# A change to a kernel

A Trainium2 kernel in Tile. Each change is traced through the code before it is run; then its result is given, and at the end why.

## The inputs

From the reference program:

~~~python
D_MODEL = 1024
BATCH = 1
SEQ = 512
DEPTH = 1
ATTN_HEADS = 8
ATTN_KV_HEADS = 2
ATTN_GROUP = ATTN_HEADS // ATTN_KV_HEADS
ATTN_HEAD_DIM = 64
ATTN_WIDTH = ATTN_HEADS * ATTN_HEAD_DIM
KV_WIDTH = ATTN_KV_HEADS * ATTN_HEAD_DIM
WINDOW = 128
ATTN_BLOCK = 128
HGRN_HEADS = 4
HGRN_DK = 128
HGRN_DV = 128
HGRN_WIDTH = HGRN_HEADS * HGRN_DK
HGRN_V_WIDTH = HGRN_HEADS * HGRN_DV
HGRN_CHUNK = 32
N_BRANCHES = 2
IN_WIDTH = ATTN_WIDTH + 2 * KV_WIDTH + 2 * HGRN_WIDTH + 2 * HGRN_V_WIDTH + N_BRANCHES * D_MODEL
PEER_HEADS = 8
PEER_N_KEYS = 128
PEER_N_EXPERTS = PEER_N_KEYS * PEER_N_KEYS
PEER_KEY_DIM = 128
PEER_TOPK = 16
PEER_TOKEN_BLOCK = 128
EPS = 1e-6
MASK_VALUE = -1e30
NSA_HEADS = 8
NSA_KV_GROUPS = 2
NSA_HPG = NSA_HEADS // NSA_KV_GROUPS
NSA_HEAD_DIM = 64
NSA_WIDTH = NSA_HEADS * NSA_HEAD_DIM
NSA_KV_WIDTH = NSA_KV_GROUPS * NSA_HEAD_DIM
CMP_BLOCK = 32
CMP_STRIDE = 16
CMP_HIDDEN = 128
SLC_BLOCK = 64
SLC_TOPK = 16
WINDOW_2 = 512
N_BRANCH = 3
MLA_HEADS = 8
def setup_inputs(seed=0):
    out = dict(first_inputs(seed))
    for name, value in second_inputs(seed + 1).items():
        if name != "x":
            out[name + "_2"] = value
    return out
def setup_inputs(seed=0):
    import zlib
    import numpy as np
    out = dict(_drawn_inputs(seed))
    spreads = {}
    factors = {'hgrn_lb_logits': 4.482,
     'hgrn_norm_g': 3.29,
     'norm_final_g': 2.875,
     'ada_b_2': 8.0,
     'norm_g_2': 8.0,
     'cmp_pos_2': 8.0,
     'cmp_k_w1_2': 6.258,
     'cmp_k_w2_2': 5.691,
     'q_norm_g_2': 8.0,
     'w_q_up_2': 2.933,
     'kv_norm_g_2': 8.0,
     'final_norm_g_2': 2.843}
    for name, (base, spread) in spreads.items():
        noise = np.random.default_rng([zlib.crc32(name.encode()), seed]).standard_normal(out[name].shape)
        drawn = base * np.exp(spread * noise) if base else spread * noise
        out[name] = __import__('jax').numpy.asarray(drawn.astype(out[name].dtype))
    for name, factor in factors.items():
        out[name] = (out[name] * factor).astype(out[name].dtype)
    return out
~~~

## The kernel

This version passes the check below. Parts that the changes do not touch are left out, as marked.

~~~python
import itertools
import math
from contextlib import ExitStack
import numpy as np
import concourse.bass as bass
import concourse.tile as tile
from concourse import mybir
from concourse._compat import with_exitstack
F32 = mybir.dt.float32
F32R = mybir.dt.float32r
BF = mybir.dt.bfloat16
I32 = mybir.dt.int32
# ... lines 13 to 17 left out
S = 512
# ... lines 19 to 25 left out
class Base:
# ... lines 27 to 31 left out
        self.flip, self.slot, self.slots = 0, -1, []
    def loads(self, ctx, bufs):
        self.wp = ctx.enter_context(self.tc.tile_pool(name="wp", bufs=bufs, reuse_waits="tile"))
    def splits(self, ctx, bufs, side=None):
        pool = ctx.enter_context(self.tc.tile_pool(name="pp", bufs=bufs, reuse_waits="tile", side=side))
# ... lines 37 to 49 left out
    def split(self, hi, lo, src, engine=None):
        self.nc.scalar.activation(hi, src, AF.Copy)
        (engine or self.nc.vector).tensor_tensor(lo, src, hi.bitcast(F32), op=OP.subtract)
# ... lines 53 to 55 left out
        raw = self.wp.tile([128, 1024], F32, name="raw")
        self.nc.sync.dma_start(raw[:, :n], src)
        return raw
    def parts(self, raw, n=1024, engine=None):
        self.slot = (self.slot + 1) % len(self.slots)
        pool = self.slots[self.slot]
        hi = pool.tile([128, 1024], F32R, name="whi")
        lo = pool.tile([128, 1024], F32R, name="wlo")
        self.split(hi[:, :n], lo[:, :n], raw[:, :n], engine)
        return hi, lo
    def stream(self, srcs, ahead):
        def steps():
            raws, at, nxt = [], 0, None
            for i in range(len(srcs) + 1):
                while at < min(len(srcs), i + ahead):
                    raws.append(self.fetch(*srcs[at]))
                    at += 1
# ... lines 73 to 116 left out
    def turn_half(self, h, y, tt, half, bank="tp"):
# ... lines 118 to 121 left out
        ks, ts = slice(half * 4, half * 4 + 4), slice(tt * 128, (tt + 1) * 128)
        p = p.rearrange("p (k t) -> p k t", k=4)
        self.split(h[0][:, ks, ts], h[1][:, ks, ts], p)
# ... lines 125 to 136 left out
HG_H, CH = 4, 32
def weave_us(main, fill):
    due = 0.0
    for us in main:
        due += us
        while due > 0:
            c = next(fill, None)
# ... lines 144 to 147 left out
def weave(main, fill, per):
    due = 0.0
    for cost in main:
        due += cost
        while due >= per:
            due -= per
            next(fill, None)
def block1(K):
    nc, tc, A = K.nc, K.tc, K.A
    x_v = A["x"].rearrange("(t p) d -> p t d", p=128)
    with ExitStack() as bctx:
# ... lines 159 to 164 left out
        with tc.manual_schedule(), tc.tile_pool(name="nrm", bufs=1, reuse_waits="tile") as T0:
# ... lines 166 to 187 left out
            rows = [K.bank() for _ in range(2)]
# ... lines 189 to 202 left out
            for tt in range(NT + 2):
# ... lines 204 to 212 left out
                if tt in (3, 4):
                    first.append(K.parts(raw.pop(0), engine=nc.gpsimd))
        P = bctx.enter_context(tc.tile_pool(name="b1", bufs=1))
# ... lines 216 to 238 left out
        def to_tok(pool, dst, p):
# ... lines 240 to 242 left out
            for tt in range(NT):
                ts = slice(tt * 128, (tt + 1) * 128)
                nc.tensor.transpose(p[:, ts], f[:, ts], K.ident)
            K.copy(dst, p.rearrange("p (a b) -> p a b", b=128))
        vh = P.tile([128, HG_H, NT, 128], F32, name="vh")
# ... lines 248 to 250 left out
        def fill_hgrn():
# ... lines 252 to 256 left out
            for hh in range(HG_H):
                to_tok(P, vh[:, hh], col_f())
                yield
            for hh in range(HG_H):
                K.copy(hgs[:, hh], col_f())
                yield
        actx = ExitStack()
        Q = actx.enter_context(tc.tile_pool(name="attn", bufs=1, reuse_waits="tile"))
        qT = Q.tile([128, 4, S], F32, name="qT")
        kT = Q.tile([128, S], F32, name="kT")
        av = Q.tile([128, NT, 128], F32, name="av")
        K.copy(kT, col_f())
        to_tok(P, av, col_f())
        for j in range(4):
            K.copy(qT[:, j], col_f())
        ya = [P.tile([128, 4, S], F32R, name="y_hi"), P.tile([128, 4, S], F32R, name="y_lo")]
        negm = P.tile([128, NT, 8], F32, name="negm")
        sums = P.tile([128, NT, 8], F32, name="sums")
        yo = Q.tile([128, NT, 512], F32, name="yo")
        class Pair:
            def __init__(self, tt, j, o):
                self.tt, self.j, self.o = tt, j, o
                self.k0 = max(tt - 1, 0)
                self.n = (tt + 1 - self.k0) * 128
                self.heads = [(i, j + 4 * i, slice(i * 64, (i + 1) * 64)) for i in range(2)]
            def scores(self):
                tt, n = self.tt, self.n
                sc = [K.bank("sc")[:, :n] for _ in range(2)]
                for i, hh, ps_ in self.heads:
                    nc.tensor.matmul(sc[i], qT[ps_, self.j, tt * 128:(tt + 1) * 128],
                                     kT[ps_, self.k0 * 128:(tt + 1) * 128], start=True, stop=False)
                for i, hh, ps_ in self.heads:
                    nc.tensor.matmul(sc[i], K.identb, abias[:, hh, 256 - n:], start=False, stop=True)
                m = Q.tile([128, 2], F32, name="sm_m", bufs=3)
                for i, hh, ps_ in self.heads:
                    nc.vector.tensor_reduce(m[:, i:i + 1], sc[i], axis=AX.X, op=OP.max)
                    nc.vector.tensor_scalar(m[:, i:i + 1], m[:, i:i + 1], 0.125, sinks[:, hh:hh + 1], op0=OP.mult, op1=OP.max)
                    nc.vector.tensor_scalar(negm[:, tt, hh:hh + 1], m[:, i:i + 1], -1.0, None, op0=OP.mult)
                self.p = [Q.tile([128, 256], F32, name="sm_p", bufs=2) for _ in range(2)]
                for i, hh, ps_ in self.heads:
                    nc.scalar.activation(self.p[i][:, :n], sc[i], AF.Exp, bias=negm[:, tt, hh:hh + 1], scale=0.125,
                                         accum_out=sums[:, tt, hh:hh + 1])
            def turn(self):
                self.pt = []
                for p in self.p:
                    tp = K.bank("tp")
                    for c in range(0, self.n, 128):
                        nc.tensor.transpose(tp[:, c:c + 128], p[:, c:c + 128], K.ident)
                    self.pt.append(Q.tile([128, 256], F32, name="sm_pt", bufs=4))
                    K.copy(self.pt[-1][:, :self.n], tp[:, :self.n])
            def values(self):
                for i, hh, ps_ in self.heads:
                    for c in range(self.n // 128):
                        nc.tensor.matmul(self.o[:, (2 * self.j + i) * 64:(2 * self.j + i + 1) * 64],
                                         self.pt[i][:, c * 128:(c + 1) * 128], av[:, self.k0 + c, ps_],
                                         start=c == 0, stop=(c + 1) * 128 == self.n)
                if self.j == 3:
                    finish(self.tt, self.o)
        def finish(tt, o):
            es = Q.tile([128, 8], F32, name="es", bufs=2)
            nc.vector.tensor_tensor(es, negm[:, tt], sinks, op=OP.add)
            nc.scalar.activation(es, es, AF.Exp)
            nc.vector.tensor_tensor(es, es, sums[:, tt], op=OP.add)
            nc.vector.reciprocal(es, es)
            nc.vector.tensor_tensor(yo[:, tt].rearrange("p (j g d) -> p g j d", g=2, d=64),
                                    o.rearrange("p (j g d) -> p g j d", g=2, d=64),
                                    es.rearrange("p (g j) -> p g j", g=2)[:, :, :, None].to_broadcast([128, 2, 4, 64]),
                                    op=OP.mult)
        def attention():
            last = None
            for tt in range(NT):
                o = K.bank("o")
                for j in range(4):
                    u = Pair(tt, j, o)
                    u.scores()
                    yield 2.0
                    u.turn()
                    if last:
                        last.values()
                    last = u
            last.values()
            for j in range(4):
                p = K.bank("tp")
                for tt in range(NT):
# ... lines 341 to 349 stand in the diff
        def fill_gates():
            ada = modulation(K, P, csil)
            for c in range(KT):
                K.copy(ga[:, c], col_f())
                yield
                next(ada)
            nc.scalar.activation(ga, ga, AF.Sigmoid)
            for c2 in range(4):
                w = K.granule(WP[c2])
                for cc in range(2):
                    c = c2 * 2 + cc
                    p = K.proj_f(w, ya, 4, cc * 512)
                    nc.vector.tensor_tensor(ga[:, c], ga[:, c], p, op=OP.mult)
                yield
                next(ada)
            for c in range(KT):
                K.copy(gh[:, c], col_f())
                yield
                next(ada)
            for _ in ada:
                pass
        hctx = ExitStack()
        T = hctx.enter_context(tc.tile_pool(name="hgrn", bufs=1, reuse_waits="tile"))
        NC = S // CH
        cmask = T.tile([128, 128], I32, name="bmask")
        nc.vector.memset(cmask, 0)
        for j in range(4):
            js = slice(j * CH, (j + 1) * CH)
            nc.vector.tensor_scalar(cmask[js, js], K.jp[js, js], 0.0, None, op0=OP.is_ge)
        scm = T.tile([128, NC, CH], F32, name="scm")
        nc.vector.memset(scm, 1.0)
        nc.vector.memset(scm[:, :, 0:1], 0.0)
        at = T.tile([128, NT, 128], F32, name="at")
        nc.vector.memset(at, 0.0)
        lf = T.tile([128, HG_H, S], F32, name="lf")
        nc.scalar.activation(lf, qh, AF.Sigmoid)
        nc.vector.tensor_tensor(qh, qh, lf, op=OP.mult)
        nc.scalar.activation(lf, hgs, AF.Sigmoid)
        nc.vector.tensor_tensor(hgs, hgs, lf, op=OP.mult)
        nc.scalar.activation(lf, kh, AF.Sigmoid)
        for hh in range(HG_H):
            nc.vector.tensor_scalar(lf[:, hh], lf[:, hh], omlb[:, hh:hh + 1], lb[:, hh:hh + 1],
                                    op0=OP.mult, op1=OP.add)
            nc.vector.tensor_scalar(kh[:, hh], lf[:, hh], -1.0, 1.0, op0=OP.mult, op1=OP.add)
        nc.scalar.activation(lf, lf, AF.Ln)
        def hgrn(yh):
            for hh in range(HG_H):
                b = T.tile([128, S], F32, name="b")
                nc.vector.tensor_tensor_scan(b, scm.rearrange("p a b -> p (a b)"), lf[:, hh], 0.0,
                                             op0=OP.mult, op1=OP.add)
                b3 = b.rearrange("p (c t) -> p c t", t=CH)
                blast = b3[:, :, CH - 1:CH]
                e = T.tile([128, S], F32, name="e", bufs=2)
                qd = T.tile([128, S], F32, name="qd")
                nc.scalar.activation(e, b, AF.Exp)
                nc.vector.tensor_tensor(qd, qh[:, hh], e, op=OP.mult)
                e = T.tile([128, S], F32, name="e", bufs=2)
                ki = T.tile([128, S], F32, name="ki")
                nc.scalar.activation(e, b, AF.Exp, scale=-1.0)
                nc.vector.tensor_tensor(ki, kh[:, hh], e, op=OP.mult)
                dec = T.tile([128, NC], F32, name="dec")
                nc.scalar.activation(dec, blast.rearrange("p c t -> p (c t)"), AF.Exp)
                e = T.tile([128, S], F32, name="e", bufs=2)
                nc.vector.tensor_tensor(e.rearrange("p (c t) -> p c t", t=CH), blast.to_broadcast([128, NC, CH]),
                                        b3, op=OP.subtract)
                nc.scalar.activation(e, e, AF.Exp)
                ke = T.tile([128, S], F32, name="ke")
                nc.vector.tensor_tensor(ke, kh[:, hh], e, op=OP.mult)
                yield 1.0
                p = K.bank("sc")
                for tt in range(NT):
                    ts = slice(tt * 128, (tt + 1) * 128)
                    nc.tensor.matmul(p[:, ts], ki[:, ts], qd[:, ts], start=True, stop=True)
                nc.vector.copy_predicated(at, cmask[:, None, :].to_broadcast([128, NT, 128]),
                                          p.rearrange("p (a b) -> p a b", b=128))
                p = K.bank("tp")
                for tt in range(NT):
                    ts = slice(tt * 128, (tt + 1) * 128)
                    nc.tensor.transpose(p[:, ts], ke[:, ts], K.ident)
                keT = T.tile([128, NT, 128], F32, name="keT")
                K.copy(keT.rearrange("p a b -> p (a b)"), p)
                yield 1.0
                st = T.tile([128, NC, 128], F32, name="st")
                nc.gpsimd.memset(st[:, 0], 0.0)
                ds = [K.bank("sc" if j < 2 else "tp") for j in range(4)]
                for c in range(NC - 1):
                    tt, j = divmod(c, 4)
                    js = slice(j * CH, (j + 1) * CH)
                    nc.tensor.matmul(ds[j][:, tt * 128:(tt + 1) * 128], keT[js, tt], vh[js, hh, tt], start=True, stop=True)
                for tt in range(NT):
                    for j in range(4):
                        c, cs = tt * 4 + j, slice(tt * 128, (tt + 1) * 128)
                        if c == 0:
                            nc.vector.tensor_copy(st[:, 1], ds[j][:, cs])
# ... lines 444 to 458 stand in the diff
                hss = T.tile([128, NT], F32, name="hss")
                nc.vector.tensor_reduce(hss, sq, axis=AX.X, op=OP.add)
                hr = T.tile([128, NT], F32, name="hr")
# ... lines 462 to 467 stand in the diff
                f = T.tile([128, S], F32, name="yf", tag="e", bufs=2)
                nc.vector.scalar_tensor_tensor(f, p, gh_col, hgs[:, hh], op0=OP.mult, op1=OP.mult)
                K.split(yh[0][:, hh], yh[1][:, hh], f)
# ... lines 471 to 479 stand in the diff
            w = K.granule(WP[4 + c2])
            for cc in range(2):
                c = c2 * 2 + cc
                p = K.proj_f(w, yh, 4, cc * 512)
                nc.vector.tensor_tensor(gh[:, c], gh[:, c], p, op=OP.mult)
                nc.gpsimd.tensor_tensor(gh[:, c], gh[:, c], ga[:, c], op=OP.add)
                K.split(mh[0][:, c], mh[1][:, c], gh[:, c])
        w_out = [K.granule(A["w_out"][g]) for g in range(2)]
        hctx.close()
    return mh, w_out
PH, PK, TOPK = 8, 128, 16
LENS = [TOPK // (i + 1) for i in range(TOPK)]
OFFS = [sum(LENS[:i]) for i in range(TOPK)]
NCAND = sum(LENS)
ND = 3
NDT = ND * 128
AHEAD = 42
USTEP = (1, 3, 5)
OHL = 2
FS = 4
FC = 26
FU = 40
PER_B, PER_C = (1.0, 1.5)
TAIL = 14
RATE = 2.7
GB = 4
UF, VF = 2, 2
OT = 8
GT = 32
GA = 4
SCRATCH = {"modrows": (3, D), "gates": (NDT // (GT), 128, PK, GT), "x1_spill": (S, D)}
def top16(K, pool, work, n, tag):
    nc = K.nc
    rest = [pool.tile([128, n], F32, name="rest_" + tag, bufs=len(work)) for _ in work]
    for vals, idx, src in work:
        nc.vector.max(out=vals[:, 0:8], in_=src)
    for (vals, idx, src), r in zip(work, rest):
        nc.vector.match_replace(out=r, in_to_replace=vals[:, 0:8], in_values=src, imm_value=-3.0e38)
    for vals, idx, src in work:
        nc.vector.max_index(out=idx[:, 0:8], in_max=vals[:, 0:8], in_values=src)
    for (vals, idx, src), r in zip(work, rest):
        nc.vector.max(out=vals[:, 8:16], in_=r)
    for (vals, idx, src), r in zip(work, rest):
        nc.vector.max_index(out=idx[:, 8:16], in_max=vals[:, 8:16], in_values=r)
def peer(K, mh, w_out):
    with ExitStack() as ctx:
        ctx.enter_context(K.tc.manual_schedule())
        return peer_body(K, mh, w_out, ctx)
def peer_body(K, mh, w_out, ctx):
    nc, tc, A = K.nc, K.tc, K.A
    K.psum(ctx, mm=4, tp=2, o=2)
    P = ctx.enter_context(tc.tile_pool(name="peer", bufs=1))
    idx0 = P.tile([128, PH * TOPK], I32, name="idx0")
    gate0 = P.tile([128, PH * TOPK], F32, name="gate0")
    act0 = P.tile([128, PH * TOPK], F32, name="act0")
    w0 = P.tile([128, PH * TOPK], F32, name="w0")
    sctx = ctx.enter_context(ExitStack())
    h0 = P.tile([128, D], F32, name="h0")
    x1d = A["x1_spill"].rearrange("(t p) d -> p t d", p=128)
    uctx = ctx.enter_context(ExitStack())
    U = uctx.enter_context(tc.tile_pool(name="usplit", bufs=2, reuse_waits="tile", side="right"))
    acts, up = {}, {}
    act0_ = P.tile([128, NDT], F32, name="act_0")
    def u_stream():
        raw, ws = {}, {}
        def fetch(a):
            if a < PK:
                raw[a] = K.fetch(A["peer_uT"][a])
        def split(a):
            if a >= PK or a in ws:
                return
            engine = nc.gpsimd if a < FC else None
            if a < FS:
                ws[a] = [U.tile([128, 1024], F32R, name="u" + n) for n in ("hi", "lo")]
                K.split(*ws[a], raw.pop(a), engine)
            else:
                ws[a] = K.parts(raw.pop(a), engine=engine)
        for a in range(UF):
            fetch(a)
            split(a)
# ... lines 560 to 582 left out
    with ExitStack() as c0:
        R = c0.enter_context(tc.tile_pool(name="h2", bufs=1, reuse_waits="tile"))
        K.splits(c0, 6, "right")
        K.slot = 1
# ... lines 587 to 590 left out
        def out_half(p, tt, half, g):
            ts, w = slice(tt * 128, (tt + 1) * 128), w_out[half * 4 + g]
            for kk in range(2):
                k, s_ = g * 2 + kk, slice(kk * 512, (kk + 1) * 512)
                K.mm3(p, (mh[0][:, k, ts], mh[1][:, k, ts]), (w[0][:, s_], w[1][:, s_]), k == 0, k == KT - 1)
# ... lines 596 to 619 left out
        for tt in (3, 0):
# ... lines 621 to 633 left out
        for _ in range(2 * (1 + len(USTEP))):
# ... lines 635 to 637 left out
    with tc.tile_pool(name="route", bufs=1, reuse_waits="tile") as R:
# ... lines 639 to 648 left out
        If = R.tile([128, 2, PH, TOPK + 1], F32, name="If")
        nc.gpsimd.memset(If, 0.0)
        V = R.tile([128, NT, 2, PH, TOPK], F32, name="V")
        I = R.tile([128, NT, 2, PH, TOPK], U32, name="I")
# ... lines 653 to 657 left out
        for _ in range(1 + len(USTEP)):
            next(early)
        for c in range(NQ + 2):
            if c < NQ:
                pj[c] = K.proj_f(next(next_q), h)
            if 1 <= c <= NQ:
                p = K.bank("tp")
                for tt in range(NT):
                    ts = slice(tt * 128, (tt + 1) * 128)
                    nc.tensor.matmul(p[:, ts], qs[c - 1][:, ts], keys[:, c - 1], start=True, stop=True)
# ... lines 668 to 672 left out
            if c >= 2:
                hh, p_ = divmod(c - 2, 2)
# ... lines 675 to 681 left out
        slots = sctx.enter_context(tc.tile_pool(name="slots", bufs=1, reuse_waits="tile", side="right"))
# ... lines 683 to 686 left out
        RB = bctx.enter_context(tc.tile_pool(name="decode", bufs=1, reuse_waits="tile"))
        def decode(tt):
# ... lines 689 to 710 left out
            at = RB.tile(kh, BF, name="at")
            nc.vector.tensor_copy(at, pos.rearrange("p h k -> p k h"))
# ... lines 713 to 717 left out
            nc.vector.tensor_tensor(ge, at[:, None].to_broadcast(shk), row_at, op=OP.is_ge)
# ... lines 719 to 733 left out
            nc.vector.tensor_tensor(at, at, oi, op=OP.subtract)
# ... lines 735 to 741 left out
            nc.vector.tensor_tensor(ge, at[:, None].to_broadcast(shk), rank_at, op=OP.is_ge)
# ... lines 743 to 774 left out
        for tt in range(NT):
            weave(decode(tt), early, PER_B)
# ... lines 777 to 779 left out
    def gate_build(G):
# ... lines 781 to 802 left out
        st = None
        for ch in range(nch):
            if ch + OHL < nch:
                onehots(ch + OHL)
            s_, o_ = divmod(ch, per)
            if o_ == 0:
                st = G.tile([128, PK, GT], F32, name="gst", bufs=1) if s_ % 2 else \
                    K.xp.tile([128, PK, GT], F32, name="gst", tag="x1")
            B, Ag = hots.pop(ch)
            for t4 in range(0, OT, 4):
# ... lines 813 to 818 left out
                nc.scalar.activation(st[:, :, t0:t0 + 4].rearrange("p a t -> p t a"),
                                     p.rearrange("p (t a) -> p t a", t=4), AF.Copy)
                yield 1.0
            if o_ == per - 1:
                for a in range(0, PK, PK // 2):
                    nc.scalar.dma_start(gd[s_][:, a:a + PK // 2], st[:, a:a + PK // 2])
    with tc.tile_pool(name="gbuild", bufs=1, reuse_waits="tile") as G:
        weave(gate_build(G), early, PER_C)
    for _ in early:
        pass
# ... lines 829 to 866 left out
    def first_tile():
        rows = [E.tile([128, D], F32, name="gath", bufs=GB) for _ in range(3)]
        rows_2(K, rows)
        nc.sync.dma_start(x[0], x1d[:, 0])
        for _ in gs:
            pass
# ... lines 873 to 877 left out
        yield from norms_2(K, x[0], rows, E.tile([128, D], F32, name="gath", bufs=GB), junk, h2, 0, "o")
# ... lines 879 to 883 left out
    vacc = [[K.bank("mm") if d < 2 else K.bank("tp") for _ in range(2)] for d in range(ND)]
    vraw, vw, wp = {}, {}, {}
# ... lines 886 to 893 left out
    for a in range(-1, PK):
# ... lines 895 to 916 left out
        for d in range(ND):
            ts = slice(d * 128, (d + 1) * 128)
            for half in range(2):
                cs = slice(half * 512, (half + 1) * 512)
                K.mm3(vacc[d][half], (wh[:, ts], wl[:, ts]), (w[0][:, cs], w[1][:, cs]), a == 0, a == PK - 1)
# ... lines 922 to 931 left out
    for _ in first:
        pass
    for tt in (2, 3):
# ... lines 935 to 1040 left out
def block2(K, x, h, wq, out):
    nc, tc, A = K.nc, K.tc, K.A
    with ExitStack() as ctx:
        K.psum(ctx, mm=2, sc=2, tp=2, o=2)
        P = ctx.enter_context(tc.tile_pool(name="b2", bufs=1, reuse_waits="tile"))
# ... lines 1046 to 1050 left out
        for tt in range(NT):
# ... lines 1052 to 1060 left out
        def proj_tile(ws, kper, cols, tt, a=h, nk=KT):
            p = K.bank()
            ts = slice(tt * 128, (tt + 1) * 128)
            for k in range(nk):
                w, s_ = ws[k // kper], slice(k % kper * cols, (k % kper + 1) * cols)
                K.mm3(p[:, :cols], (a[0][:, k, ts], a[1][:, k, ts]), (w[0][:, s_], w[1][:, s_]), k == 0, k == nk - 1)
            return p
        with ExitStack() as c1:
            K.splits(c1, 6, "right")
            with tc.tile_pool(name="b2p", bufs=1, reuse_waits="tile", side="right") as T:
                rows = T.tile([128, 3, D], F32, name="rows")
                rows_2(K, [rows[:, i] for i in range(3)])
                def norm_tile(tt):
                    y = T.tile([128, D], F32, name="y", bufs=2)
                    junk = T.tile([128, D], BF, name="sqj")
                    for _ in norms_2(K, x[tt], [rows[:, i] for i in range(3)], y, junk, h, tt, "tp"):
                        pass
# ... lines 1078 to 1085 left out
                def heads_n(tt):
                    flat = qk.pop(tt).rearrange("p a b -> p (a b)")
                    ts = slice(tt * 128, (tt + 1) * 128)
                    for dst, c0, n in ((qn, 0, 4), (kn, 512, 2)):
# ... lines 1090 to 1094 left out
                        if n == 4:
                            nc.scalar.activation(dst[:, :, ts], p, AF.Copy, scale=0.125)
                        else:
                            nc.vector.tensor_copy(dst[:, :, ts], p)
# ... lines 1099 to 1202 left out
        def key_units(tt):
            ts = slice(tt * 128, (tt + 1) * 128)
            for br in range(2):
                o = shared_bank()
                for hh in range(NSA_H):
                    j, g = hh % 4, hh // 4
                    gs = slice(g * 64, (g + 1) * 64)
                    u = Unit(tt, qn[gs, j, ts], kn[gs, br, :(tt + 1) * 128], sums[:, tt, 1 + br, hh:hh + 1],
# ... lines 1211 to 1223 left out
        def mla_units(tt):
            ts = slice(tt * 128, (tt + 1) * 128)
# ... lines 1226 to 1234 left out
            for hh in range(MLA_H):
                u = Unit(tt, qF[:, hh, ts], kF[:, hh, :(tt + 1) * 128], ms[:, hh:hh + 1],
# ... lines 1237 to 1248 left out
        def attention():
            line, after = [None] * (LAG + LAGV + 1), None
            for u in itertools.chain(units(), (None,) * (LAG + LAGV + 2)):
                if isinstance(u, float):
                    yield u
                    continue
                while u and u.needs and u.needs not in done:
                    yield 1.0
                if u:
                    u.scores()
                yield u.us if u else 0.5
                if after:
                    while "z" not in done:
                        yield 1.0
                    after()
                    after = None
                line = [u] + line[:LAG + LAGV]
                if line[LAG]:
                    line[LAG].turn()
                if line[LAG + LAGV]:
                    line[LAG + LAGV].values()
                    after = line[LAG + LAGV].post and line[LAG + LAGV].post()
        def mix(tt, o, k0):
# ... lines 1272 to 1274 left out
            ks, ts = slice(k0, k0 + 4), slice(tt * 128, (tt + 1) * 128)
            mt = late["T"].tile([128, 4, 128], F32, name="mt", bufs=2)
            nc.vector.tensor_tensor(mt, p.rearrange("p (j t) -> p j t", j=4), late["z"][k0 // 4][:, :, ts], op=OP.mult)
            m = late["m"]
            K.split(m[0][:, ks, ts], m[1][:, ks, ts], mt)
# ... lines 1280 to 1334 left out
        def blocks():
            with tc.tile_pool(name="cmp", bufs=1, reuse_waits="tile", side="right") as T:
# ... lines 1337 to 1398 left out
        def heads(T):
# ... lines 1400 to 1420 left out
            for tt in range(NT):
                ts = slice(tt * 128, (tt + 1) * 128)
                p, pv = K.bank(), K.bank()
                for o, cs in ((p, slice(0, 512)), (pv, slice(512, 1024))):
                    K.mm3(o, (lat[0][:, 2, ts], lat[1][:, 2, ts]), (w[0][:, cs], w[1][:, cs]), True, True)
# ... lines 1426 to 1452 left out
        def out_tiles(tts):
            for half in range(2):
                cs = slice(half * 512, (half + 1) * 512)
                def product(tt, p, w, g):
                    ts = slice(tt * 128, (tt + 1) * 128)
                    for kk in range(2):
                        k, s_ = g * 2 + kk, slice(kk * 512, (kk + 1) * 512)
                        K.mm3(p, (late["m"][0][:, k, ts], late["m"][1][:, k, ts]), (w[0][:, s_], w[1][:, s_]),
# ... lines 1461 to 1488 left out
        def fill():
            with ExitStack() as r:
                R = r.enter_context(tc.tile_pool(name="mla", bufs=1, reuse_waits="tile", side="right"))
                with tc.tile_pool(name="sqs", bufs=1, reuse_waits="tile", side="right") as tmp:
# ... lines 1493 to 1518 left out
        f = fill()
        weave_us(attention(), f)
        for _ in f:
            pass
        actx.close()
        K.splits(ctx, 2)
        for i, _ in enumerate(out_tiles((2, 3))):
# ... lines 1526 to 1617 left out
~~~

## The check

Each version is built for the chip and then run in the instruction-level simulator with its race detector on. The run must end, and the outputs must be finite and agree with the reference within bounds. A version can fail by a data race, a semaphore race, a deadlock, NaN or inf, wrong values, a read of memory that it has not written, or a refusal by the build. The simulator fills memory that was never written with NaN and refuses most reads of bytes that still belong to an earlier tile. Tile gives a tile its slot at its first write; tiles of one tag take their slots in the order in which the code first writes them, while other ready work may be reordered; a deadlock over slots is found when the kernel is built.

## Change 1, to the kernel above

~~~diff
--- before.py
+++ after.py
@@ -341,9 +341,10 @@
                     nc.tensor.transpose(p[:, tt * 128:(tt + 1) * 128], yo[:, tt, j * 128:(j + 1) * 128], K.ident)
                 K.split(ya[0][:, j], ya[1][:, j], p)
         fill = fill_hgrn()
-        weave(attention(), fill, 2.0)
-        for _ in fill:
-            pass
+        with tc.manual_schedule(engines={nc.tensor.engine}):
+            weave(attention(), fill, 2.0)
+            for _ in fill:
+                pass
         actx.close()
         gh = K.xp.tile([128, KT, S], F32, name="gh", tag="x1")
         WP = A["w_proj"]
@@ -444,15 +445,14 @@
                         elif c + 1 < NC:
                             nc.vector.scalar_tensor_tensor(st[:, c + 1], st[:, c], dec[:, c:c + 1], ds[j][:, cs],
                                                            op0=OP.mult, op1=OP.add)
-                    yield 0.5
+                yield 1.0
                 o = K.bank("o")
                 for tt in range(NT):
-                    ts = slice(tt * 128, (tt + 1) * 128)
-                    nc.tensor.matmul(o[:, ts], at[:, tt], vh[:, hh, tt], start=True, stop=False)
-                    for j in range(4):
-                        c = tt * 4 + j
-                        nc.tensor.matmul(o[j * 32:(j + 1) * 32, ts], qd[:, c * CH:(c + 1) * CH], st[:, c],
-                                         start=False, stop=True, tile_position=(0, j * 32))
+                    nc.tensor.matmul(o[:, tt * 128:(tt + 1) * 128], at[:, tt], vh[:, hh, tt], start=tt == 0, stop=False)
+                for c in range(NC):
+                    tt, j = divmod(c, 4)
+                    nc.tensor.matmul(o[j * 32:(j + 1) * 32, tt * 128:(tt + 1) * 128], qd[:, c * CH:(c + 1) * CH], st[:, c],
+                                     start=False, stop=c >= NC - 4, tile_position=(0, j * 32))
                 o3 = o.rearrange("p (t v) -> p t v", v=128)
                 sq = T.tile([128, NT, 128], F32, name="sq", tag="e", bufs=2)
                 nc.scalar.activation(sq.rearrange("p a b -> p (a b)"), o, AF.Square)
@@ -462,6 +462,7 @@
                 K.rsqrt_mean(hr, hss, 128)
                 y = T.tile([128, NT, 128], F32, name="y", tag="ki")
                 nc.vector.tensor_tensor(y, o3, hr[:, :, None].to_broadcast([128, NT, 128]), op=OP.mult)
+                yield 1.0
                 p = K.bank("tp")
                 for tt in range(NT):
                     nc.tensor.transpose(p[:, tt * 128:(tt + 1) * 128], y[:, tt], K.ident)
@@ -471,9 +472,10 @@
                 yield 1.0
         yh = [T.tile([128, 4, S], F32R, name="yh_hi"), P.tile([128, 4, S], F32R, name="yh_lo", tag="y_lo")]
         fill = fill_gates()
-        weave(hgrn(yh), fill, 1.0)
-        for _ in fill:
-            pass
+        with tc.manual_schedule(engines={nc.tensor.engine}):
+            weave(hgrn(yh), fill, 1.0)
+            for _ in fill:
+                pass
         nc.scalar.activation(gh, gh, AF.Sigmoid)
         mh = [K.hp.tile([128, KT, S], F32R, name="hT_hi"), K.hp.tile([128, KT, S], F32R, name="hT_lo")]
         for c2 in range(4):
~~~

### Trace

1. The hunks, in order.
 - Hunk 1 puts `weave(attention(), fill, 2.0)` and its drain under `tc.manual_schedule(engines={nc.tensor.engine})`. It touches the order of TensorE work on banks `sc`, `tp`, `o` and the `sm_*` tags.
 - Hunk 2 replaces `yield 0.5` in each of four `tt` trips by one `yield 1.0`. It changes the flags on bank `o` to `start=tt == 0` and `stop=c >= NC - 4`, with all four `at` products first and then 16 state products.
 - Hunk 3 adds `yield 1.0` after `y`, before the transposes into a `tp` bank.
 - Hunk 4 puts `weave(hgrn(yh), fill, 1.0)` and its drain under the same TensorE manual order. It touches tags `e`, `ki`, `y_lo` and the banks.

2. Hunk 1, softmax slots in TensorE program order. Can `sm_pt`, `bufs=4`, run out? Pair u writes two tiles in `u.turn()` while `last` still holds two, so four are live. `last.values()` then reads the older two before the next pair's `turn()`. `sm_p` with `bufs=2` is written in `scores()` and transposed in the same pair's `turn()`, ahead of the next `scores()`. Neither tag needs a later TensorE instruction to free a slot for an earlier one.

3. Hunk 1, bank `o`. `o = K.bank("o")` for tt=1 is taken before tt=0's last `values()`, but its first write comes in `values()` of pair (1,0), called one pair later. That is after pair (0,3)'s `values()` and `finish(0, o)`. Even a single bank would be enough. The bank choice inside `col_f` and the body of `fill_hgrn` are partly left out and are not judged.

4. Hunk 2, flags. Does `start=tt == 0` lose any `at` product? The tt=0 product writes 128 partitions, so all four quadrants. The Trainium skill's PSUM page says `first_mm` clears the written-bits of the whole 2 KiB bank on every quadrant written. Products tt=1..3 go to disjoint columns whose bits are clear, so they overwrite and set them. State products c=0, c=7 (tt=1, j=3) and c=15 then find set bits and add. The old form had each `start=True` clear the whole bank, after the previous tt's sum was complete. The new form depends on tt=0 being first, as the code has it. The flags give right values.

5. Hunk 2, positions and reads. The output at partitions `j * 32` matches `tile_position=(0, j * 32)`. The inputs `qd` and `st` start at partition 0 and span 128, so all state products use the same row tile. `st[:, 15]` comes from c=14, inside the loop bound `c + 1 < NC`. Each `ds` bank has 4 column blocks; c=15 is skipped and not read. This closes.

6. Count of filler steps. The old cost per head was 1 + 1 + 4*0.5 + 1 = 5. The new cost is 1 (after `ke`) + 1 (after `keT`) + 1 (after `st`) + 1 (after `y`) + 1 (end) = 5. With `per` 1.0 each head advances `fill_gates` five times, 20 in all. `fill_gates` yields 8 (`ga`) + 4 (`c2`) + 8 (`gh`) = 20. The totals agree.

7. Hunk 4, tiles shared between the two generators. `yh` takes its low half by `P.tile([128, 4, S], F32R, name="yh_lo", tag="y_lo")`. `ya` took its own by `P.tile(..., name="y_lo")`. `P` has `bufs=1`, so both tiles use one slot, given to `yh_lo` at its first write once every accessor of `ya[1]` is done. Those accessors include `p = K.proj_f(w, ya, 4, cc * 512)` in `fill_gates`. The body of `proj_f` is left out, but it is handed the hi/lo pair, as `K.mm3` is elsewhere, to multiply in split form. Is the last such product ahead, in TensorE order, of everything that needs `yh_lo`?

8. Placement by hand. Filler steps 1 to 8 do `ga` columns; steps 9, 10, 11 and 12 do `c2` = 0, 1, 2, 3. Head 0 runs steps 1-5 and head 1 runs steps 6-10. Head 2's first yield, after `ke`, runs step 11 (`c2`=2). Next in TensorE order come head 2's products `matmul(p[:, ts], ki[:, ts], qd[:, ts])`, the `ke` transposes, and only then step 12 (`c2`=3), the last reader of `ya[1]`.

9. What waits on `yh_lo` before that? At head 0's end, `K.split(yh[0][:, hh], yh[1][:, hh], f)` writes `yh[1]` by the VectorE subtract, which reads `f`. That subtract cannot run before step 12's products. VectorE is not in manual order, so it can be deferred and other VectorE work can pass it. The deferral still holds `f` alive, and `f` is `T.tile([128, S], F32, name="yf", tag="e", bufs=2)`.

10. Slots of tag `e`, two of them. After head 0, one is held by `f(0)`. Head 1 makes three `e` tiles, `sq` and `f(1)`. Each of the first four is consumed without needing `yh_lo`: by `qd`, `ki` and `ke` for the `e` tiles, and by `hss` for `sq`. They can therefore cycle through the other slot. `f(1)` takes it and is also held, since its own subtract writes `yh[1][:, 1]`. Both slots are now held.

11. Head 2 starts with `e = T.tile([128, S], F32, name="e", bufs=2)` and `nc.scalar.activation(e, b, AF.Exp)`. It needs a slot of tag `e`, and tiles of one tag are first written in code order, so it cannot overtake `f(1)`. No `e` means no `qd(2)` and no `ki(2)`, so head 2's `ki`/`qd` products cannot issue. In manual order they stand in front of step 12's products.

12. The cycle: head 2's `e` waits for the release of `f(0)` or `f(1)`; those wait for their subtracts into `yh_lo`; the subtracts wait for the `y_lo` slot; that waits for the `c2`=3 products on `ya`; and those stand on TensorE behind head 2's products, which wait for head 2's `e`. Does the version before have it? There TensorE is free to run the `c2`=3 products early, since they need only `ya`, weights, a bank and `ga`, none made by `hgrn`. The manual order closes the loop.

13. Could a drain or another placement rescue it? The `for _ in fill` drain comes after all of `hgrn`, and the step counts of step 8 are fixed by the yields. The extra yield in hunk 3 keeps 5 per head, so `c2`=3 stays after head 2's score products.

14. Hunk 3 on its own: `y` (tag `ki`) and bank `o` stay live over one filler step. The next `ki` write belongs to the next head, after the transposes of `y`. The inner banks of `modulation` are left out and not judged.

15. Weighing. The accumulation flags hold. The slot cycle over `y_lo` and `e` needs no particular timing and is met while slots are being assigned, before any value is computed. The one unprinted link is that `proj_f` reads `ya[1]`, which its pair argument makes very likely. The forecast is a deadlock found by the build.

Verdict before the run: it deadlocks (chance of passing: 7 in 100).

### Result

The version deadlocked.

~~~text
DeadlockException: Deadlock detected!
Tile yh_lo_1591 (needed by I-1851, InstTensorTensor from kernel.py::52) is waiting for a slot of tag 'y_lo' of pool 'b1' (bufs=1); all of that tag's slots are held by y_lo_476.
Tile b_2472 (needed by I-2473, InstTensorScalarPtr from kernel.py::399) is waiting for a slot of tag 'b' (without tag= or offset=, a tile's tag is its name) of pool 'hgrn' (bufs=1); all of that tag's slots are held by b_2180.
Tile st_2572 (needed by I-2573, InstMemset from kernel.py::434) is waiting for a slot of tag 'st' (without tag= or offset=, a tile's tag is its name) of pool 'hgrn' (bufs=1); all of that tag's slots are held by st_2284.
Tile e_2182 (needed by I-2184, InstActivation from kernel.py::405) is waiting for a slot of tag 'e' (without tag= or offset=, a tile's tag is its name) of pool 'hgrn' (bufs=2); all of that tag's slots are held by yf_1848, yf_2139.
Tile whi_2398 (needed by I-2400, InstActivation from kernel.py::51) is waiting for a slot of tag 'whi' (without tag= or offset=, a tile's tag is its name) of pool 'pp' (bufs=2); all of that tag's slots are held by whi_2252, whi_2325.
Tile raw_2608 (needed by I-2609, InstDMACopy from kernel.py::57) is waiting for a slot of tag 'raw' (without tag= or offset=, a tile's tag is its name) of pool 'wp' (bufs=4); all of that tag's slots are held by raw_2396, raw_2440, raw_2492, raw_2540.
If the tiles on a line above must be live at the same time, raise bufs= for their tag or give some of them another tag.
  line 1616, in kernel: with tile.TileContext(nc) as tc:
~~~

## Trying a fix

Steps 8 to 12 found this: yh_lo_1591 waits for y_lo_476, while yf_1848 and yf_2139 block e_2182. The c2=3 products must precede head 2's on TensorE. Quickening the filler supplies that without more space, unlike another y_lo tag or a third e slot.

~~~diff
--- before.py
+++ after.py
@@ -474,5 +474,5 @@
         fill = fill_gates()
         with tc.manual_schedule(engines={nc.tensor.engine}):
-            weave(hgrn(yh), fill, 1.0)
+            weave(hgrn(yh), fill, 0.91)
             for _ in fill:
                 pass
~~~

After ten yields due is 0.90, so ten filler steps have run as before. Head 2's first yield raises it to 1.90 and runs steps 11 and 12, putting the last reads of ya ahead of head 2's products. Then yh_lo gets its slot and both yf tiles can be released. The gh steps come one yield earlier, and the rest of ada falls at the final yield; unprinted bank choices in modulation are the remaining risk, and a modest one. Chance of passing: 80 in 100.

The patched version passed the check.

The run confirms that placing the `c2`=3 products earlier ends the deadlock; the patched version was not run on a chip. It cures the fault and keeps every hunk, both manual orders included. The filler no longer matches the 20 yields one for one, and the margin rests on the count of yields. By the count of step 10, `bufs=3` on tag `e` would also break the cycle, if 2 KiB more per partition fits; no run tested it.

## Why change 1 failed

A manual order must not put an old tile's last reader behind work that needs that tile's release, directly or through other slots. The rule comes from the code's tags and emission order; the message confirms the waits for slots, and the patched run confirms the order on TensorE. Before the change, TensorE was outside manual order, so the `ya` products could run ahead of head 2's.

On a chip. The build stops while the instructions are being ordered, so no program exists and nothing reaches a chip.

The trace in hindsight. The forecast was right, and steps 7 to 12 decided it.

Step 14 is false in "bank `o` stay live over one filler step": the last printed read of `o3` makes `y`, before the new `yield 1.0`; only `y` crosses it. Step 13 holds for the rate of 1.0 that it counted with.

Step 7 rested on the left-out body of `proj_f`; the held low half of `ya` supports it. Steps 3 and 14 left `col_f` and `modulation` unjudged. The patched version keeps both manual orders, the new flags and both yields, and passes with them together, so the doubts of steps 2 to 5 and 14 are settled for the simulator in that combination; no run tested a hunk alone.

To carry over. When an engine is put in manual order over two interleaved generators, and one generator's tile reuses a tag whose old tile the other still reads, count yields to place that last read. Then check whether work queued before it on that engine waits, directly or through tiles that hold other slots, for a write that is itself waiting for the reused slot.
